# A change to a kernel

A Trainium2 kernel in raw Bass. Each change is traced through the code before it is run; then its result is given, and at the end why.

## The inputs

From the reference program:

~~~python
D_MODEL = 1024
BATCH = 1
SEQ = 128
DEPTH = 2
DEC_BATCH = 1
DEC_SEQ = 256
PAST_LEN = 128
GRID_W = 64
MOD_CHUNKS = 6
EPS = 1e-6
POOL_WIDTH = D_MODEL // 2
POOL_GROUPS = 4
POOL_GROUP_W = POOL_WIDTH // POOL_GROUPS
POOL_WINDOWS = (2, 4, 8, 16)
N_Q_HEADS = 8
N_KV_HEADS = 2
GQA_GROUP = N_Q_HEADS // N_KV_HEADS
HEAD_DIM = 64
ATTN_WIDTH = N_Q_HEADS * HEAD_DIM
KV_WIDTH = N_KV_HEADS * HEAD_DIM
WINDOW = 128
BLOCK = 128
ROPE_BASE = 10000.0
ATTN_SCALE = HEAD_DIM ** -0.5
SSD_HEADS = 16
SSD_HEADDIM = 64
SSD_INNER = SSD_HEADS * SSD_HEADDIM
SSD_GROUPS = 2
HEADS_PER_GROUP = SSD_HEADS // SSD_GROUPS
D_STATE = 128
CONV_W = 5
CHUNK = 128
CONV_CH = SSD_INNER + 2 * SSD_GROUPS * D_STATE
N_BRANCH = 3
D_FF = 4 * D_MODEL
IN_SIZES = (POOL_WIDTH, ATTN_WIDTH, KV_WIDTH, KV_WIDTH, SSD_INNER, CONV_CH, 2 * SSD_HEADS, N_BRANCH * D_MODEL)
IN_COLS = sum(IN_SIZES)
kernel_name = "hybrid_pool_swa_ssd_prefix_dit_step"
~~~

The reference program's inputs, by name, type and shape:

~~~text
x_prompt: float32 [1, 128, 1024]
x_sample: float32 [1, 256, 1024]
cache_k: float32 [1, 2, 128, 2, 64]
cache_v: float32 [1, 2, 128, 2, 64]
state_ssd: float32 [1, 2, 2, 16, 64, 128]
c: float32 [1, 1024]
c_ctx: float32 [1024]
w_mod: float32 [2, 1024, 6144]
b_mod: float32 [2, 6144]
norm1_g: float32 [2, 1024]
norm2_g: float32 [2, 1024]
w_in: float32 [2, 1024, 6944]
pool_w: float32 [2, 4, 128, 128]
pool_scale: float32 [2, 512]
w_pool_o: float32 [2, 512, 1024]
q_norm_g: float32 [2, 64]
k_norm_g: float32 [2, 64]
attn_sink: float32 [2, 8]
w_attn_o: float32 [2, 512, 1024]
conv_w: float32 [2, 5, 1536]
conv_b: float32 [2, 1536]
dt_bias: float32 [2, 2, 16]
a_log: float32 [2, 2, 16]
d_skip: float32 [2, 16]
ssd_norm_g: float32 [2, 1024]
w_ssd_o: float32 [2, 1024, 1024]
w_out: float32 [2, 1024, 1024]
w_mlp1: float32 [2, 1024, 4096]
w_mlp2: float32 [2, 4096, 1024]
~~~

## The kernel

This version passes the check below. Parts that the changes do not touch are left out, as marked.

~~~python
from contextlib import ExitStack
import numpy as np
import concourse.bass as bass
from concourse import mybir
F32 = mybir.dt.float32
F32R = mybir.dt.float32r
ALU = mybir.AluOpType
ACT = mybir.ActivationFunctionType
AX_X = mybir.AxisListType.X
P = 128
D = 1024
KT = D // P
DEPTH = 2
CTX = 128
LAT = 256
T = CTX + LAT
TT = T // P
EPS = 1e-6
HD = 64
NQ, NKV = 8, 2
NQK = NQ + NKV
# ... lines 22 to 25 left out
SH = 16
HG = 8
# ... lines 28 to 38 left out
PPW = 8 + CTX + 8 + LAT + 8
SEG = ((0, CTX), (CTX, T))
# ... lines 41 to 47 stand in the diff
    def run(l, name, n, first=0):
        return [(l, name, i) for i in range(first, first + n)]
# ... lines 50 to 55 left out
        fill = [u for name, n in POOL_FILL for u in run(l, name, n)]
# ... lines 57 to 118 left out
GATES = {"gpa": 0, "gpb": 1, "gaa": 2, "gab": 3, "gsa": 4, "gsb": 5}
GATED = {"poa": 0, "pob": 1, "aoa": 2, "aob": 3, "so": 4}
# ... lines 121 to 127 stand in the diff
def constants():
    out = np.zeros((P, CONST_COLS), np.float32)
    r = np.arange(P)
    def put(name, value):
        a, b = CONST[name]
        out[:value.shape[0], a:b] = value.reshape(value.shape[0], -1)
# ... lines 134 to 141 left out
    rope = np.zeros((P, 2, 2, HD), np.float32)
    for t in range(2):
        pos = t * P + r
        for half, at in enumerate((pos // GRID_W, pos % GRID_W)):
# ... lines 146 to 150 left out
    edge = np.zeros((P, 4, 2, 8), np.float32)
    for g, w in enumerate(WINDOWS):
        for i in range(8):
            edge[:, g, 0, i] = w / (min(i + w // 2, CTX) - max(i - w // 2, 0))
            at = CTX - 8 + i
# ... lines 156 to 161 stand in the diff
                  norm2_g, w_in, pool_w, pool_scale, w_pool_o, q_norm_g, k_norm_g, attn_sink, w_attn_o, conv_w,
                  conv_b, dt_bias, a_log, d_skip, ssd_norm_g, w_ssd_o, w_out, w_mlp1, w_mlp2,
                  y_prompt, y_sample, new_k, new_v, new_state):
    def rows(w):
# ... lines 166 to 184 left out
    with ExitStack() as ctx:
        def sb(name, shape, dt=F32):
            return ctx.enter_context(nc.sbuf_tensor(name, shape, dt))
# ... lines 188 to 190 left out
        def sem(name):
            return ctx.enter_context(nc.semaphore(name))
        slots = [sb_two_types(f"raw{i}", f"wlo{i}", [P, 1024]) for i in range(RAW)]
        raw, wlo = [r[:] for r, _ in slots], [w[:] for _, w in slots]
        whi = sb("whi", [P, WS, 1024], F32R)
        xT = sb("xT", [P, KT, T])
        def rows_of(name):
# ... lines 198 to 205 stand in the diff
        arena_g = sb("arena_g", [P, 4 * T + KT * T])
        arena_s = sb("arena_s", [P, 7680])
# ... lines 208 to 216 stand in the diff
        rows_b = sb("rows_b", [48, P])
        pcols = sb("pcol", [P, DEPTH, 148])
        pw = sb("pw", [P, 4, P])
        bcast = sb("bcast", [P, 216])
        kvc = sb("kvc", [P, 2, P])
        modcs = sb("modc", [P, DEPTH, 48, 2])
        coefs = sb("coef", [P, DEPTH, 2, KT, 2])
# ... lines 224 to 233 stand in the diff
        y_ps = ctx.enter_context(nc.psum_tensor("y_ps", [P, 2, 512], F32))
        aux = y_ps[:, 1, :]
        ybank = y_ps[:, 0, :]
        def const(name):
            a, b = CONST[name]
            return cst[:, a:b]
        ident, upper, lower, ones = const("ident"), const("upper"), const("lower"), const("ones")
# ... lines 241 to 246 stand in the diff
        modrow = arena_s[:, 4096 + 4 * PPW:4096 + 4 * PPW + 512]
        gate = [arena_g[:, k * T:(k + 1) * T] for k in range(4)]
        merged = arena_g[:, 4 * T:].rearrange("p (k t) -> p k t", k=KT)
# ... lines 250 to 252 left out
        ew = arena_s[:, 0:2048].rearrange("p (b h i) -> p b h i", b=2, h=HG)
# ... lines 254 to 262 left out
        pu = arena_s[:, 4096:4096 + 4 * PPW].rearrange("p (g t) -> p g t", g=4)
# ... lines 264 to 269 stand in the diff
            return (pcol[:, 0:60].rearrange("p (w j) -> p w j", w=CONV_W), pcol[:, 60:72], pcol[:, 72:80], pcol[:, 80:88],
# ... lines 271 to 273 left out
        (dtr, dtv, dta, dte, dtw, dtl, dtm, dtd, dtf, adt, acs, eac, etot, wdec) = [dts[:, i] for i in range(14)]
# ... lines 275 to 283 left out
        tri_ready, ctrans, csil_ready, c4_ready = (sem("tri_ready"), sem("ctrans"), sem("csil_ready"),
# ... lines 285 to 294 left out
        scores_ready, nbias_ready, probs_exp, sexp_ready, probs_ready = (sem("scores_ready"), sem("nbias_ready"),
                                                            sem("probs_exp"), sem("sexp_ready"), sem("probs_ready"))
# ... lines 297 to 299 left out
        cpad_ready, conv_ready, silu_ready, xtm_done, xtm_ready = (sem("cpad_ready"), sem("conv_ready"),
# ... lines 301 to 312 stand in the diff
        zs_ready, yz_ready, ysq_ready, yn_ready, ytrans, ssd_hi, ssd_ready = (sem("zs_ready"), sem("yz_ready"),
# ... lines 314 to 353 left out
        def tm_cols(i):
            return slice(i * P, (i + 1) * P)
        CV = ((0, P), (CTX + 2, CTX + 2 + P), (CTX + 2 + P, CVW))
        @block.sync
        def _(sp):
# ... lines 359 to 370 left out
            def wide(l, name, i, w, k0, c0):
                issue(l, name, i, w[k0:k0 + 256, c0:c0 + 512], 512)
# ... lines 373 to 495 left out
        def _(pe):
            pe.wait_ge(const_loaded, 48)
            nc.tensor.transpose(aux[:, 0:16], crow, ident[0:16, 0:16]).then_inc(ctrans, 1)
            pe.wait_ge(x_loaded, 32)
            for k in range(KT):
                if k >= 4:
                    pe.wait_ge(x_mlp, k - 3)
                for t in range(TT):
                    last = nc.tensor.transpose(bank[k % 4][:, tm_cols(t)], xbuf[:, t, tm_cols(k)], ident)
                last.then_inc(xtrans, 1)
# ... lines 506 to 512 stand in the diff
                    if before is not None:
                        signal, value = freed(before)
# ... lines 515 to 627 left out
                def scores(i):
# ... lines 629 to 632 left out
                    for h in range(2):
                        part = slice(64 * h, 64 * h + 64)
# ... lines 635 to 661 left out
                def pool_mix(g):
                    pe.wait_ge(pooled_ready, l * 4 + g + 1)
                    dst = claim((l, "pmix", g))
                    nc.tensor.matmul(dst[:, 0:CTX], pw[:, g, :], pu[:, g, 8:8 + CTX], start=True, stop=True,
                                     skip_group_check=True)
                    nc.tensor.matmul(dst[:, CTX:T], pw[:, g, :], pu[:, g, 16 + CTX:16 + T], start=True,
                                     stop=True, skip_group_check=True).then_inc(pmix_done, 1)
                fillers = [(name, i) for name, n in POOL_FILL + SSD_FILL for i in range(n)]
                filled = [0]
                def fill(n=1):
                    for _ in range(n):
                        name, i = fillers[filled[0]]
                        filled[0] += 1
                        if name in GATES:
                            gemm_cm(name, i, ahi, alo, 4 * (i % 2), i % 2 == 0, i % 2 == 1)
                            continue
                        if name == "poa" and i == 0:
                            pe.wait_ge(pmix_ready, l * 4 + 4)
                        if name == "aoa" and i == 0:
                            pe.wait_ge(attn_ready, l * 12 + 12)
                        gemm_cm(name, i, bhi, blo, 4 if name[0] == "a" else 0, True, True)
# ... lines 683 to 694 left out
                    pv(i)
                if l == 0:
# ... lines 697 to 702 stand in the diff
                        nc.tensor.matmul(aux[:, at:at + 16], tri[e], adt[:, at:at + 16], start=True, stop=True,
                                         skip_group_check=True)
                ins = nc.tensor.matmul(aux[:, 96:192], ones, adt, start=True, stop=True, skip_group_check=True)
                ins.then_inc(cum_done, 1)
                pe.wait_ge(decay_ready, l + 1)
# ... lines 708 to 731 stand in the diff
                    if e == 0:
# ... lines 733 to 739 left out
                for g in range(2):
# ... lines 741 to 750 left out
                    def yoff(n, t, e, s):
                        single(g, n)
                        a, b = CV[t]
                        nc.tensor.matmul(aux, bc_cm[:, 2 + g, a:b], st[:, s, :], start=True, stop=True).then_inc(aux_done, 1)
                    slot = SSD_SLOTS[g]
                    single(g, 0)
                    for t, (a, b) in enumerate(CV):
# ... lines 758 to 792 stand in the diff
                    fill(slot[9])
                    yoff(10, 1, 1, 3)
                    fill(slot[10])
# ... lines 796 to 802 left out
                    gemm_tm("z", i, 512)
# ... lines 804 to 810 stand in the diff
                    if k >= 4:
                        pe.wait_ge(ssd_ready, l * KT + k - 3)
                    for t in range(TT):
# ... lines 814 to 856 left out
            for k in range(KT):
                if k >= 4:
                    pe.wait_ge(out_staged, k - 3)
                for t in range(TT):
                    ins = nc.tensor.transpose(bank[k % 4][:, tm_cols(t)], xT[:, k, tm_cols(t)], ident)
                ins.then_inc(ytm_done, 1)
# ... lines 863 to 870 stand in the diff
            nc.scalar.activation(csil[:].rearrange("p v k -> p (v k)"), aux[:, 0:16], ACT.Silu).then_inc(csil_ready, 1)
# ... lines 872 to 876 left out
            def weights_to(end):
                while split[0] < end:
# ... lines 879 to 886 left out
                    nc.scalar.copy(dst, src).then_inc(hi_ready, 1)
                    split[0] += 1
            for l in range(DEPTH):
# ... lines 890 to 892 left out
                def done(name, i, m=None, of=l):
                    act.wait_ge(gemm_step, step_end(of, name, i, m))
                def squares(of, norm, k):
# ... lines 896 to 901 left out
                    nc.scalar.activation(tb[:, k % 2, 0:T], xT[:, k, :], ACT.Square).then_inc(sq_ready, 1)
# ... lines 903 to 939 left out
                for t in range(TT):
# ... lines 941 to 943 left out
                    nc.scalar.copy(val[:, t, :], src[:, 128:256]).then_inc(qkv_ready, 1)
                    nc.scalar.copy(dtr[:, t * 32:t * 32 + 32], src[:, 256:KVD_COLS]).then_inc(kvd_ready, 1)
                ahead("q", 3)
                for t in range(TT):
                    done("q", 3, t)
                    nc.scalar.copy(qk[:, t, 0:512], bank[BANKS[l, "q", t][0]][:]).then_inc(qkv_ready, 1)
                def conv_in(b):
                    ahead("xbc", 2 * b + 1)
                    for m in range(2):
# ... lines 953 to 958 left out
                        nc.scalar.copy(cpad[:, j % 2, 4 + CTX:4 + T], src[:, CTX:T]).then_inc(cpad_ready, 1)
                def conv_out(b):
                    for j in (2 * b, 2 * b + 1):
                        act.wait_ge(conv_ready, l * 12 + j + 1)
                        dst = tb[:, 2 + j % 2, 0:CVW] if j < 8 else bc_cm[:, j - 8, :]
                        nc.scalar.activation(dst, tb[:, 2 + j % 2, 0:CVW], ACT.Silu).then_inc(silu_ready, 1)
                def x_copies(b):
                    for j in (2 * b, 2 * b + 1):
# ... lines 967 to 969 left out
                        nc.scalar.copy(dst, src).then_inc(xtm_ready, 1)
                act.wait_ge(pads_zeroed, (l + 1) * 6)
                for b in range(6):
# ... lines 973 to 976 left out
                    if b == 0:
                        act.wait_ge(qkss_ready, l + 1)
                        nc.scalar.activation(rsq, ssq, ACT.Sqrt, bias=eps, scale=1.0 / HD).then_inc(qkroot_ready, 1)
                for b in range(2):
                    ahead("pool", 2 * b + 1)
                    for m in range(2):
                        done("pool", 2 * b + 1, m)
                        g = 2 * b + m
# ... lines 985 to 997 stand in the diff
                    nc.scalar.copy(kdup[:, n, :].rearrange("p (h a d) -> p h a d", h=2, a=2),
                                          src.rearrange("p (h d) -> p h d", h=2).unsqueeze(2).to_broadcast([P, 2, 2, 64]))\
                        .then_inc(kdup_ready, 1)
                for t in range(TT):
                    act.wait_ge(qkT_done, l * 5 + t + 1)
                    nc.scalar.copy(qT[:, :, tm_cols(t)], qkT_at[t].rearrange("p (h t) -> p h t", h=4)).then_inc(qkT_ready, 1)
                for kv in range(2):
                    act.wait_ge(qkT_done, l * 5 + 4 + kv)
                    nc.scalar.copy(kT[:, kv, :], qkT_at[3 + kv]).then_inc(qkT_ready, 1)
                def prob_exp(i):
# ... lines 1008 to 1012 left out
                    for h in range(2):
                        nc.scalar.activation(prob[:, h, 0:n], seg_ps[:, h, 0:n], ACT.Exp, bias=nbias[:, h:h + 1], scale=SCALE,
                                             accum_out=den[:, h:h + 1]).then_inc(probs_exp, 1)
                    act.wait_ge(sadd_ready, l * 12 + i + 1)
                    nc.scalar.activation(sexp, sadd, ACT.Exp).then_inc(sexp_ready, 1)
                def attn_round(i):
                    t, hp = i // 4, i % 4
                    act.wait_ge(pv_done, l * 12 + i + 1)
                    nc.scalar.copy(bhi[4 + hp][:, tm_cols(t)], ybank[:, 384:512]).then_inc(attn_hi, 1)
                def pool_round(g):
                    act.wait_ge(pmix_done, l * 4 + g + 1)
                    src = bank[BANKS[l, "pmix", g][0]]
                    nc.scalar.activation(bhi[g][:, :], src[:, 0:T], ACT.Copy, scale=pscol[:, g:g + 1]).then_inc(pmix_hi, 1)
# ... lines 1026 to 1045 left out
                def fill(n=1):
                    for _ in range(n):
                        name, i = filler[filled[0]]
                        filled[0] += 1
                        ahead(name, i)
                        if name in GATES and i % 2 == 1:
                            gate_rows(name, i)
                prob_exp(0)
                for i in range(12):
# ... lines 1055 to 1057 left out
                    nc.scalar.copy(probT[:, :, 0:n * P], y_ps[:, :, 0:n * P]).then_inc(pT_ready, 1)
                    if i < 11:
                        prob_exp(i + 1)
                    if 4 <= i < 8:
                        pool_round(i - 4)
# ... lines 1063 to 1068 stand in the diff
                nc.scalar.activation(etot, aux[:, 96:192], ACT.Exp).then_inc(acs_ready, 1)
# ... lines 1070 to 1080 stand in the diff
                    return signal
                for g in range(2):
                    def keep(n, dst, signal, value):
                        evac(g, n, dst, signal)
# ... lines 1085 to 1092 stand in the diff
                    keep(2, st[:, 1, :], st_ready, (l * 2 + g) * 2 + 2)
                    seg_exp(g, 2)
                    fill(slot[2])
# ... lines 1096 to 1118 left out
                for t in range(TT):
                    if t == 2:
                        act.wait_ge(ysq_ready, l * TT + 1)
# ... lines 1122 to 1125 left out
                act.wait_ge(ysq_ready, (l + 1) * TT)
                nc.scalar.activation(yrs, ysum, ACT.Sqrt, bias=eps, scale=1.0 / INNER).then_inc(yroot_ready, 1)
# ... lines 1128 to 1130 left out
                for k in range(KT):
                    act.wait_ge(ytrans, l * KT + k + 1)
                    spare = (seg_ps[:, 0, :], seg_ps[:, 1, :], ybank, aux)[k % 4]
                    nc.scalar.activation(ahi[k][:, :], spare[:, 0:T], ACT.Copy, scale=ssdcol[:, k:k + 1]).then_inc(ssd_hi, 1)
# ... lines 1135 to 1174 left out
        def _(dve):
# ... lines 1176 to 1180 left out
            def link(ins):
                linked[0] += 1
                ins.then_inc(dve_link, 1)
                dve.wait_ge(dve_link, linked[0])
# ... lines 1185 to 1194 left out
            for l in range(DEPTH):
# ... lines 1196 to 1199 left out
                def done(name, i, m=None):
                    dve.wait_ge(gemm_step, step_end(l, name, i, m))
# ... lines 1202 to 1256 left out
                def conv(b):
                    ahead("xbc", 2 * b + 1)
                    for j in (2 * b, 2 * b + 1):
# ... lines 1260 to 1266 left out
                        for w in range(1, CONV_W):
                            ins = nc.vector.scalar_tensor_tensor(row, src[:, w:w + CVW], convw[:, w, j:j + 1], row, ALU.mult, ALU.add)
# ... lines 1269 to 1271 left out
                def qk_norm():
                    dve.wait_ge(qksq_ready, l + 1)
                    heads = [P, TT, NQK, HD]
                    nc.vector.tensor_reduce(ssq, rtmp.rearrange("p t (h d) -> p t h d", d=HD), AX_X, ALU.add).then_inc(qkss_ready, 1)
# ... lines 1276 to 1281 left out
                    for t in range(TT):
                        nc.vector.tensor_tensor(qkh[:, t, 0:8], qkh[:, t, 0:8], qg.unsqueeze(1).to_broadcast([P, 8, HD]), ALU.mult)
                        ins = nc.vector.tensor_tensor(qkh[:, t, 8:10], qkh[:, t, 8:10], kg.unsqueeze(1).to_broadcast([P, 2, HD]),
# ... lines 1285 to 1287 left out
                def qk_rope():
                    qkh = qk.rearrange("p t (h d) -> p t h d", d=HD)
                    rt = rtmp.rearrange("p t (h d) -> p t h d", d=HD)
                    for t in (1, 2):
                        link(nc.vector.tensor_tensor(rt[:, 0], qkh[:, t], rope[:, t - 1, 0:1, :].to_broadcast([P, NQK, HD]), ALU.mult))
                        dve.wait_ge(qkrot_half, l * 4 + 2 * t)
                        ins = nc.vector.tensor_tensor(qkh[:, t], rt[:, 0], rt[:, t], ALU.add)
                        if t == 1:
                            link(ins)
                    ins.then_inc(qkrot_ready, 1)
                def softplus():
# ... lines 1299 to 1324 stand in the diff
                qk_rope()
# ... lines 1326 to 1330 left out
                def head_max(i):
# ... lines 1332 to 1338 left out
                    nc.vector.tensor_tensor(sadd, nbias, sink[:, 2 * hp:2 * hp + 2], ALU.add).then_inc(sadd_ready, 1)
# ... lines 1340 to 1347 left out
                def attn_rest(i):
                    t, hp = i // 4, i % 4
                    dve.wait_ge(attn_hi, l * 12 + i + 1)
                    nc.vector.tensor_tensor(blo[4 + hp][:, tm_cols(t)], ybank[:, 384:512], bhi[4 + hp][:, tm_cols(t)].bitcast(F32),
                                            ALU.subtract).then_inc(attn_ready, 1)
                def pooled(g):
                    dve.wait_ge(pwin_ready, l * 4 + g + 1)
                    a, b = 8, 16 + T
                    nc.vector.scalar_tensor_tensor(pu[:, g, a:b], pwin[:, g % 2, a:b], 1.0 / WINDOWS[g], pu[:, g, a:b],
                                                   ALU.mult, ALU.subtract).then_inc(pooled_ready, 1)
                def pool_rest(g):
                    dve.wait_ge(pmix_hi, l * 4 + g + 1)
                    nc.vector.scalar_tensor_tensor(blo[g][:, :], bank[BANKS[l, "pmix", g][0]][:, 0:T], pscol[:, g:g + 1],
                                                   bhi[g][:, :].bitcast(F32), ALU.mult, ALU.subtract).then_inc(pmix_ready, 1)
# ... lines 1362 to 1367 left out
                def fill(n=1):
                    for _ in range(n):
                        name, i = filler[filled[0]]
                        filled[0] += 1
                        ahead(name, i)
                        if name not in GATED:
                            continue
                        half, attn = name[2] == "b", name[0] == "a"
                        for m in range(2):
                            k = 4 * half + 2 * i + m
                            at = 8 * attn + k
                            done(name, i, m)
                            gated(k, at, (l, name, 2 * i + m), mtmp if attn else merged[:, k, :], gate[k % 4] if attn else merged[:, k, :])
                            if attn:
                                dve.wait_ge(gated_ready, l * 24 + at + 1)
                                link(nc.vector.tensor_tensor(merged[:, k, :], merged[:, k, :], mtmp, ALU.add))
# ... lines 1384 to 1386 left out
                for i in range(12):
# ... lines 1388 to 1395 left out
                    if i >= 8:
# ... lines 1397 to 1402 stand in the diff
                nc.vector.tensor_tensor(wdec, wdec, dta, ALU.mult).then_inc(wdec_ready, 1)
# ... lines 1404 to 1411 stand in the diff
                def heads(rows):
                    return rows.rearrange("p (h d) -> p h d", d=HD)
                def next_state(g, n, t, e, src, dst):
# ... lines 1415 to 1417 left out
                    nc.vector.tensor_tensor(st[:, dst, :], st[:, dst, :], aux, ALU.add).then_inc(aux_free, 1)
                def y_diag(g, t):
# ... lines 1420 to 1422 left out
                    nc.vector.tensor_tensor(xbuf[:, t, cols], xbuf[:, t, cols], ybank, ALU.add).then_inc(y_free, 1)
                    dve.wait_ge(y_free, (l * 2 + g) * 3 + t + 1)
                def y_off(g, n, t, e):
                    cols = slice(g * 512, g * 512 + 512)
                    dve.wait_ge(aux_done, (l * 2 + g) * 13 + n + 1)
                    nc.vector.tensor_tensor(heads(ytmp), heads(aux), per_head(eac, t, e, g), ALU.mult).then_inc(aux_free, 1)
                    dve.wait_ge(aux_free, (l * 2 + g) * 13 + n + 1)
                    link(nc.vector.tensor_tensor(xbuf[:, t, cols], xbuf[:, t, cols], ytmp, ALU.add))
                for g in range(2):
# ... lines 1432 to 1442 stand in the diff
                    fill(slot[2])
                    next_state(g, 3, 2, 1, 1, 3)
                    fill(slot[3])
# ... lines 1446 to 1474 left out
                for t in range(TT):
                    nc.vector.tensor_scalar(xbuf[:, t, :], xbuf[:, t, :], yrs[:, t:t + 1], None, ALU.mult).then_inc(yn_ready, 1)
                ahead("gsb", 3)
                for k in range(KT):
                    dve.wait_ge(ssd_hi, l * KT + k + 1)
                    spare = (seg_ps[:, 0, :], seg_ps[:, 1, :], ybank, aux)[k % 4]
                    nc.vector.scalar_tensor_tensor(alo[k][:, :], spare[:, 0:T], ssdcol[:, k:k + 1], ahi[k][:, :].bitcast(F32),
                                                   ALU.mult, ALU.subtract).then_inc(ssd_ready, 1)
# ... lines 1483 to 1493 left out
                def add_to_x(k, gain, psum, signal):
                    for v, (a, b) in enumerate(SEG):
                        ins = nc.vector.scalar_tensor_tensor(xT[:, k, a:b], psum[:, a:b], modc[:, gain + k, v:v + 1], xT[:, k, a:b],
# ... lines 1497 to 1505 left out
                for q in range(4):
                    for b in range(4):
                        ahead("mlp", 16 * q + 2 * b + 1)
                        for m in range(2):
# ... lines 1510 to 1516 left out
                            nc.vector.tensor_tensor(blo[k][:, :], row, bhi[k][:, :].bitcast(F32), ALU.subtract).then_inc(hid_ready, 1)
# ... lines 1518 to 1526 left out
        def _(pool):
            pool_links = [0]
            def link(ins):
                pool_links[0] += 1
                ins.then_inc(pool_link, 1)
                pool.wait_ge(pool_link, pool_links[0])
            for l in range(DEPTH):
                pool.wait_ge(qkv_ready, (l + 1) * 6)
                nc.gpsimd.tensor_tensor(rtmp, qk, qk, ALU.mult).then_inc(qksq_ready, 1)
                pool.wait_ge(qkn_ready, l + 1)
                for t in (1, 2):
# ... lines 1538 to 1540 left out
                    for j in range(2):
                        half = s[:, :, j, :].unsqueeze(1).to_broadcast([P, NQK, 2, 16])
# ... lines 1543 to 1545 left out
                for g in range(4):
# ... lines 1547 to 1557 left out
                    s = pwin[:, g % 2, :]
                    for a, b in ((8, 8 + CTX), (16 + CTX, 16 + T)):
# ... lines 1560 to 1565 stand in the diff
                    return nc.gpsimd.tensor_tensor(dst.rearrange("p (h d) -> p h d", d=HD),
                                                   xbuf[:, t, g * 512:g * 512 + 512].rearrange("p (h d) -> p h d", d=HD),
                                                   values[:, a:a + 8].unsqueeze(2).to_broadcast([P, HG, HD]), ALU.mult)
                def dtx_rows(g, t):
# ... lines 1570 to 1572 left out
                    weighted(dtx[:, 1, :], dta, g, t, 1).then_inc(dtx_ready, 1)
                def skip_rows(g, t):
                    pool.wait_ge(dtx_ready, (l * 2 + g) * 3 + t + 1)
                    pool.wait_ge(dtxd_ready, (l * 2 + g) * 4 + 4)
                    rows = xbuf[:, t, g * 512:g * 512 + 512].rearrange("p (h d) -> p h d", d=HD)
                    nc.gpsimd.tensor_tensor(rows, rows, dskip[:, g * 8:g * 8 + 8].unsqueeze(2).to_broadcast([P, HG, HD]), ALU.mult)\
                        .then_inc(xd_ready, 1)
                for g in range(2):
                    def to_end(buf, t, e, n):
# ... lines 1582 to 1595 stand in the diff
        "w_in", "pool_w", "pool_scale", "w_pool_o", "q_norm_g", "k_norm_g", "attn_sink", "w_attn_o", "conv_w", "conv_b",
# ... lines 1597 to 1613 left out
~~~

## The check

Each version is built for the chip and then run in the instruction-level simulator with its race detector on. The run must end, and the outputs must be finite and agree with the reference within bounds. A version can fail by a data race, a semaphore race, a deadlock, NaN or inf, wrong values, a read of memory that it has not written, or a refusal by the build. The simulator fills memory that was never written with NaN and refuses most reads of bytes that still belong to an earlier tile. The race detector takes semaphore waits and drains, with what follows from them, as order. Queue order serves between TensorE's matmuls and transposes, except in the row-tile case below; on another engine it does not order a compute instruction's write after an earlier compute instruction's read, whatever the distance. It also counts as data races, when nothing orders them, two engines on one PSUM bank and 32-partition quadrant, reads included; two matmuls from different row tiles of one tiling mode into one bank and quadrant; and two Pool instructions in which different Q7 cores both read or both write the same 16 partitions, the cores being counted from each operand's start partition. A wait on an engine's compute instruction covers its earlier compute instructions. Most reads of SBUF or PSUM bytes last written under another tensor's name are refused, padding included.

## Change 1, to the kernel above

~~~diff
--- before.py
+++ after.py
@@ -41,7 +41,7 @@
 STEPS_OF = {"mod1": 1, "mod2": 1, "kvd": 3, "q": 3, "z": 3}
 POOL_FILL = (("gpa", 4), ("gpb", 4), ("poa", 2), ("pob", 2))
 SSD_FILL = (("gaa", 4), ("aoa", 2), ("gab", 4), ("aob", 2), ("gsa", 4))
-SSD_SLOTS = ((1, 1, 1, 1, 0, 1, 1, 1, 1, 0, 0, 0, 0), (1, 1, 1, 1, 0, 1, 1, 1, 1, 0, 0, 0, 0))
+SSD_SLOTS = ((2, 1, 1, 1, 0, 1, 1, 1, 0, 0, 0, 0, 0), (1, 1, 1, 1, 0, 1, 1, 1, 1, 0, 0, 0, 0))
 MOD_LATE = 10
 MOD_AT = {16 * q + j: 7 * q + j // 2 for q in range(4) for j in range(1, 15, 2)}
 def unit_order():
@@ -121,7 +121,7 @@
 CONST = {}
 _c = 0
 for _name, _n in (("ident", P), ("upper", P), ("lower", P), ("ones", P), ("mask1", P), ("mask2", P),
-                  ("rope", 2 * 2 * HD), ("edge", 4 * 16), ("comb", 16), ("eps", 1)):
+                  ("rope", 2 * 2 * HD), ("edge", 4 * 16), ("comb", 16), ("eps", 1), ("slot", 10)):
     CONST[_name] = (_c, _c + _n)
     _c += _n
 CONST_COLS = _c
@@ -156,6 +156,9 @@
             edge[:, g, 1, i] = w / (min(at + w // 2, CTX) - max(at - w // 2, 0))
     put("edge", edge)
     put("eps", np.full((P, 1), EPS, np.float32))
+    kinds = np.zeros((6, 8), np.float32)
+    kinds[:, 0:4] = ((1, -1, -1, 1), (0, 1, 0, -1), (0, 0, 1, 1), (1, 1, 0, 0), (1, 1, 0, 0), (0, 0, 1, 1))
+    put("slot", np.concatenate([kinds[:, r % 32 // 4].T, (r[:, None] % 4 == np.arange(4)[None, :]).astype(np.float32)], 1))
     put("comb", np.tile(np.kron(np.eye(8), [[1, 0], [0, 1], [1, 0], [0, 1]]), (4, 1)).astype(np.float32))
     return out
 def backbone_step(nc, consts, x_prompt, x_sample, cache_k, cache_v, state_ssd, c, c_ctx, w_mod, b_mod, norm1_g,
@@ -198,8 +201,8 @@
             t = sb(name, [P, KT, T], F32R)
             return [t[:, k, :] for k in range(KT)]
         ahi, alo = rows_of("ahi"), rows_of("alo")
-        bhi = rows_of("bhi")
-        blo = [sb(f"blo{k}", [P, T], F32R)[:] for k in range(4)]
+        bhi_all, blo_low = sb("bhi", [P, KT, T], F32R), sb("blo", [P, 4, T], F32R)
+        bhi, blo = [bhi_all[:, k, :] for k in range(KT)], [blo_low[:, k, :] for k in range(4)]
         gate2_blo = [sb_two_types(f"gate2_{k}", f"blo{k}", [P, T]) for k in range(4, 8)]
         gate2 = [g[:] for g, _ in gate2_blo]
         blo += [lo[:] for _, lo in gate2_blo]
@@ -208,9 +211,8 @@
         xbuf = sb("xbuf", [P, TT, INNER])
         bc_cm = sb("bc_cm", [P, 4, CVW])
         b_tm = sb("b_tm", [P, TT, 2 * P])
-        cbs = sb("cbs", [P, TT, P])
+        cbs = sb("cbs", [P, 2, TT, P])
         cst = sb("cst", [P, CONST_COLS])
-        tri_r = sb("tri_r", [P, 2, P], F32R)
         mask_r = sb("mask_r", [P, 3, P], F32R)
         tb = sb("tb", [P, 4, 392])
         rows_a = sb("rows_a", [100, P])
@@ -224,10 +226,6 @@
         csil = sb("csil", [P, 2, KT])
         c4 = sb("c4", [P, KT * 60])
         dts = sb("dts", [P, 14, TT * 2 * SH])
-        adt_hi = sb("adt_hi", [P, TT * 2 * SH], F32R)
-        adt_lo = sb("adt_lo", [P, TT * 2 * SH], F32R)
-        nadt_hi = sb("nadt_hi", [P, TT * 2 * SH], F32R)
-        nadt_lo = sb("nadt_lo", [P, TT * 2 * SH], F32R)
         small = sb("small", [P, 112])
         bank = [ctx.enter_context(nc.psum_tensor(f"bank{i}", [P, 512], F32)) for i in range(4)]
         seg_ps = ctx.enter_context(nc.psum_tensor("seg_ps", [P, 2, 512], F32))
@@ -241,6 +239,8 @@
         rope = const("rope").rearrange("p (t s d) -> p t s d", t=2, s=2)
         edge = const("edge").rearrange("p (g e i) -> p g e i", g=4, e=2)
         comb, eps = const("comb"), const("eps")
+        hi_part, full_part, keep_row, unit_row, keep_col, unit_col = (const("slot")[:, i:i + 1] for i in range(6))
+        own_head = const("slot")[:, 6:10]
         tri = (upper, lower)
         qkT_at = (seg_ps[:, 0, :], seg_ps[:, 1, :], ybank, aux, seg_ps[:, 0, :])
         crow = arena_s[0:16, 0:P]
@@ -264,6 +264,12 @@
         pwin = arena_s[:, 4096 + 4 * PPW:4096 + 6 * PPW].rearrange("p (g t) -> p g t", g=2)
         cpad = arena_s[:, 6544:6544 + 2 * CPW].rearrange("p (j t) -> p j t", j=2)
         mtmp = tb[:, 2, 0:T]
+        acs_hi = bhi_all[:, 2:4, :].rearrange("p k t -> p (k t)")
+        acs_col = bhi_all[:, 2:4, :].rearrange("p k t -> p (k t)").rearrange("p (i n) -> p i n", n=P)
+        acs_row = bhi_all[:, 0:2, :].rearrange("p k t -> p (k t)")
+        adt_slots = tb[:].rearrange("p a b -> p (a b)")[:, 0:6 * P]
+        acs_part = tb[:].rearrange("p a b -> p (a b)")[:, 784:784 + 6 * P]
+        spread = blo_low[:].rearrange("p k t -> p (k t)")[:, 0:8 * P].rearrange("p (b h i) -> p b h i", b=2, h=4)
         ytmp = tb[:].rearrange("p a b -> p (a b)")[:, 0:512]
         def columns(l):
             pcol = pcols[:, l, :]
@@ -301,12 +307,15 @@
                                                    sem("silu_ready"), sem("xtm_done"), sem("xtm_ready"))
         pu_ready, pooled_ready, pmix_done, pmix_hi, pmix_ready = (sem("pu_ready"), sem("pooled_ready"),
                                                    sem("pmix_done"), sem("pmix_hi"), sem("pmix_ready"))
+        acsT_done, acsT_ready, rows_ready, spread_ready = (sem("acsT_done"), sem("acsT_ready"), sem("rows_ready"),
+                                                           sem("spread_ready"))
         dt_step, dt_act, adt_ready, cum_done, acs_ready, rem_ready, decay_ready, wdec_ready = (
             sem("dt_step"), sem("dt_act"), sem("adt_ready"), sem("cum_done"), sem("acs_ready"), sem("rem_ready"),
             sem("decay_ready"), sem("wdec_ready"))
         aux_done, aux_free = sem("aux_done"), sem("aux_free")
         cbm_ready, dtxd_ready, dtx_ready, xd_ready = sem("cbm_ready"), sem("dtxd_ready"), sem("dtx_ready"), sem("xd_ready")
         st_ready, stT_ready = sem("st_ready"), sem("stT_ready")
+        seg_taken = sem("seg_taken")
         seg_done, exp_ready, w_ready, ydiag_done, y_free = (sem("seg_done"), sem("exp_ready"), sem("w_ready"),
                                                             sem("ydiag_done"), sem("y_free"))
         state_loaded, state_staged, state_out = sem("state_loaded"), sem("state_staged"), sem("state_out")
@@ -506,7 +515,7 @@
             pe.wait_ge(x_mlp, KT)
             pe.wait_ge(csil_ready, 1)
             pe.wait_ge(c4_ready, 2)
-            pe.wait_ge(tri_ready, 4)
+            pe.wait_ge(tri_ready, 3)
             for l in range(DEPTH):
                 def claim(tile):
                     b, before = BANKS[tile]
@@ -697,6 +706,11 @@
                     mod_columns(0, 1)
                 pe.wait_ge(modc_ready, l * 2 + 2)
                 pe.wait_ge(adt_ready, l + 1)
+                pe.wait_ge(probs_exp, l * 24 + 24)
+                for i in range(6):
+                    ins = nc.tensor.matmul(seg_ps[:, i // 4, tm_cols(i % 4)], adt_slots[:, tm_cols(i)], tri[i % 2], start=True, stop=True,
+                                           skip_group_check=True)
+                ins.then_inc(acsT_done, 1)
                 for t in range(TT):
                     for e in range(2):
                         at = t * 32 + e * 16
@@ -708,24 +722,14 @@
                 def single(g, n):
                     if n or g:
                         pe.wait_ge(aux_free, (l * 2 + g) * 13 + n)
-                def seg(g, i, t, e):
+                def seg(g, i):
                     if i or g:
-                        pe.wait_ge(exp_ready, (l * 2 + g) * 6 + i)
-                    if i == 0 and g == 0:
-                        pe.wait_ge(probs_exp, l * 24 + 24)
-                    m = tri_r[:, e, :]
+                        pe.wait_ge(seg_taken, (l * 2 + g) * 6 + i)
+                    pe.wait_ge(spread_ready, (l * 2 + g) * 6 + i + 1)
                     for half in range(2):
-                        a = t * 32 + e * 16 + g * 8 + half * 4
-                        dst = seg_ps[:, half, :].rearrange("p (h i) -> p h i", h=4)
-                        nc.tensor.matmul(dst, mask_r[:, 0, :], mask_r[:, 2 - e, :].unsqueeze(1).to_broadcast([P, 4, P]),
-                                         start=True, stop=False, skip_group_check=True)
-                        for part in (nadt_hi, nadt_lo):
-                            nc.tensor.matmul(dst, m, part[:, a:a + 4].unsqueeze(2).to_broadcast([P, 4, P]), start=False,
-                                             stop=False, skip_group_check=True)
-                        for h in range(4):
-                            for n, part in enumerate((adt_hi, adt_lo)):
-                                ins = nc.tensor.matmul(dst[:, h], part[:, a + h:a + h + 1].to_broadcast([P, P]), m,
-                                                       start=False, stop=h == 3 and n == 1, skip_group_check=True)
+                        part = slice(64 * g + 32 * half, 64 * g + 32 * half + 32)
+                        ins = nc.tensor.matmul(seg_ps[:, half, :], acs_row[part, tm_cols(i)],
+                                               spread[part, i % 2].rearrange("p h i -> p (h i)"), start=True, stop=True)
                     ins.then_inc(seg_done, 1)
                 def ydiag(g, t, e):
                     pe.wait_ge(w_ready, (l * 2 + g) * 6 + 2 * t + e + 1)
@@ -758,35 +762,35 @@
                         ins = nc.tensor.matmul(aux[:, tm_cols(t)], bc_cm[:, g, a:b], bc_cm[:, 2 + g, a:b], start=True, stop=True,
                                                skip_group_check=True)
                     ins.then_inc(aux_done, 1)
-                    seg(g, 0, 0, 0)
                     fill(slot[0])
+                    seg(g, 0)
                     pe.wait_ge(state_loaded, (l * 2 + g + 1) * 32)
                     transposes4(1, stage[:, 1])
-                    seg(g, 1, 0, 1)
+                    seg(g, 1)
                     fill(slot[1])
                     transposes4(2, stage[:, 2])
                     ydiag(g, 0, 0)
-                    seg(g, 2, 1, 0)
+                    seg(g, 2)
                     fill(slot[2])
                     ydiag(g, 0, 1)
                     state_sum(3, 2)
                     fill(slot[3])
                     state_sum(4, 1)
-                    seg(g, 3, 1, 1)
+                    seg(g, 3)
                     fill(slot[4])
                     state_sum(5, 0)
                     ydiag(g, 1, 0)
                     fill(slot[5])
                     pe.wait_ge(stT_ready, (l * 2 + g) * 2 + 1)
                     transposes4(6, stage[:, 0])
-                    seg(g, 4, 2, 0)
+                    seg(g, 4)
                     fill(slot[6])
                     ydiag(g, 1, 1)
                     state_sum(7, 0)
                     fill(slot[7])
                     pe.wait_ge(stT_ready, (l * 2 + g) * 2 + 2)
                     transposes4(8, stage[:, 0])
-                    seg(g, 5, 2, 1)
+                    seg(g, 5)
                     fill(slot[8])
                     ydiag(g, 2, 0)
                     yoff(9, 1, 0, 0)
@@ -804,7 +808,7 @@
                 for i in range(4):
                     gemm_cm("gsb", i, ahi, alo, 4 * (i % 2), i % 2 == 0, i % 2 == 1)
                 pe.wait_ge(yn_ready, l * TT + TT)
-                pe.wait_ge(exp_ready, (l + 1) * 12)
+                pe.wait_ge(seg_taken, (l + 1) * 12)
                 pe.wait_ge(aux_free, (l + 1) * 26)
                 spare = (seg_ps[:, 0, :], seg_ps[:, 1, :], ybank, aux)
                 for k in range(KT):
@@ -863,8 +867,6 @@
         @block.scalar
         def _(act):
             act.wait_ge(const_loaded, 48)
-            nc.scalar.copy(tri_r[:], cst[:, CONST["upper"][0]:CONST["lower"][1]].rearrange("p (s n) -> p s n", s=2))\
-                .then_inc(tri_ready, 1)
             for n, name in enumerate(("ident", "mask1", "mask2")):
                 nc.scalar.copy(mask_r[:, n, :], const(name)).then_inc(tri_ready, 1)
             act.wait_ge(ctrans, 1)
@@ -985,13 +987,11 @@
                         src = bank[BANKS[l, "pool", g][0]]
                         nc.scalar.copy(pu[:, g, 8:8 + CTX], src[:, 0:CTX])
                         nc.scalar.copy(pu[:, g, 16 + CTX:16 + T], src[:, CTX:T]).then_inc(pu_ready, 1)
-                act.wait_ge(dt_step, l * 5 + 2)
+                act.wait_ge(dt_step, l * 3 + 2)
                 nc.scalar.activation(dte, dta, ACT.Exp, scale=-1.0).then_inc(dt_act, 1)
                 nc.scalar.activation(dtf[:, 0:32], alog, ACT.Exp).then_inc(dt_act, 1)
-                act.wait_ge(dt_step, l * 5 + 3)
+                act.wait_ge(dt_step, l * 3 + 3)
                 nc.scalar.activation(dtl, dtw, ACT.Ln).then_inc(dt_act, 1)
-                act.wait_ge(dt_step, l * 5 + 5)
-                nc.scalar.copy(adt_hi[:], adt).then_inc(dt_act, 1)
                 act.wait_ge(qkrot_ready, l + 1)
                 act.wait_ge(param_loaded, (l + 1) * 9 * 16)
                 for n, src in enumerate((qk[:, 1, 512:640], qk[:, 2, 512:640], kvc[:, 0, :], qk[:, 0, 512:640])):
@@ -1063,6 +1063,11 @@
                     attn_round(i)
                 if l == 0:
                     mod_rows(0, 1)
+                act.wait_ge(acsT_done, l + 1)
+                done("pob", 1)
+                acsT = seg_ps[:].rearrange("p b n -> p (b n)")[:, 0:6 * P]
+                nc.scalar.copy(acs_hi, acsT).then_inc(acsT_ready, 1)
+                nc.scalar.activation(acs_part, acsT, ACT.Copy, scale=full_part).then_inc(acsT_ready, 1)
                 act.wait_ge(cum_done, l + 1)
                 nc.scalar.copy(acs, aux[:, 0:96]).then_inc(acs_ready, 1)
                 nc.scalar.activation(eac, aux[:, 0:96], ACT.Exp).then_inc(acs_ready, 1)
@@ -1070,11 +1075,14 @@
                 act.wait_ge(rem_ready, l + 1)
                 nc.scalar.activation(wdec, dtm, ACT.Exp).then_inc(decay_ready, 1)
                 def seg_exp(g, i):
-                    act.wait_ge(seg_done, (l * 2 + g) * 6 + i + 1)
+                    n = (l * 2 + g) * 6 + i + 1
+                    act.wait_ge(seg_done, n)
                     if i >= 2 or g:
                         act.wait_ge(ydiag_done, (l * 2 + g) * 6 + i - 1)
-                    nc.scalar.activation(ew[:, i % 2].rearrange("p h i -> p (h i)"), seg_ps[:].rearrange("p b n -> p (b n)"),
-                                         ACT.Exp).then_inc(exp_ready, 1)
+                    rows = ew[:, i % 2].rearrange("p h i -> p (h i)")
+                    nc.scalar.activation(rows, seg_ps[:].rearrange("p b n -> p (b n)"), ACT.Relu, scale=-1.0).then_inc(seg_taken, 1)
+                    act.wait_ge(seg_taken, n)
+                    nc.scalar.activation(rows, rows, ACT.Exp, scale=-1.0).then_inc(exp_ready, 1)
                 def evac(g, n, dst, signal):
                     act.wait_ge(aux_done, (l * 2 + g) * 13 + n + 1)
                     nc.scalar.copy(dst, aux).then_inc(signal, 1)
@@ -1085,8 +1093,8 @@
                         act.wait_ge(signal, value)
                         act.sem_inc(aux_free, 1)
                     slot = SSD_SLOTS[g]
+                    fill(slot[0])
                     seg_exp(g, 0)
-                    fill(slot[0])
                     keep(1, st[:, 0, :], st_ready, (l * 2 + g) * 2 + 1)
                     seg_exp(g, 1)
                     fill(slot[1])
@@ -1299,26 +1307,22 @@
                     by_t = lambda v: v.rearrange("p (t h) -> p t h", t=TT)
                     wide = lambda v: v.unsqueeze(1).to_broadcast([P, TT, 2 * SH])
                     nc.vector.tensor_tensor(by_t(dtv), by_t(dtr), wide(dtb), ALU.add).then_inc(dt_step, 1)
-                    dve.wait_ge(dt_step, l * 5 + 1)
+                    dve.wait_ge(dt_step, l * 3 + 1)
                     nc.vector.scalar_tensor_tensor(dta, dtv, -1.0, dtv, ALU.mult, ALU.max).then_inc(dt_step, 1)
-                    dve.wait_ge(dt_act, l * 4 + 1)
+                    dve.wait_ge(dt_act, l * 3 + 1)
                     nc.vector.tensor_scalar(dtw, dte, 1.0, None, ALU.add).then_inc(dt_step, 1)
-                    dve.wait_ge(dt_step, l * 5 + 3)
+                    dve.wait_ge(dt_step, l * 3 + 3)
                     link(nc.vector.tensor_scalar(dtm, dtw, 1.0, None, ALU.is_equal))
                     link(nc.vector.scalar_tensor_tensor(dtd, dtw, -1.0, dtm, ALU.add, ALU.add))
                     link(nc.vector.reciprocal(dtd, dtd))
-                    dve.wait_ge(dt_act, l * 4 + 3)
+                    dve.wait_ge(dt_act, l * 3 + 3)
                     link(nc.vector.tensor_tensor(dtl, dtl, dtd, ALU.mult))
                     link(nc.vector.tensor_tensor(dtl, dtl, dtm, ALU.add))
                     link(nc.vector.tensor_tensor(dtl, dtl, dte, ALU.mult))
-                    nc.vector.scalar_tensor_tensor(dta, dtv, 0.0, dtl, ALU.max, ALU.add).then_inc(dt_step, 1)
-                    dve.wait_ge(dt_step, l * 5 + 4)
-                    nc.vector.scalar_tensor_tensor(by_t(adt), by_t(dta), -1.0, wide(dtf[:, 0:32]), ALU.mult, ALU.mult)\
-                        .then_inc(dt_step, 1)
-                    dve.wait_ge(dt_act, l * 4 + 4)
-                    link(nc.vector.tensor_tensor(adt_lo[:], adt, adt_hi[:].bitcast(F32), ALU.subtract))
-                    nc.vector.tensor_scalar(nadt_hi[:], adt_hi[:].bitcast(F32), -1.0, None, ALU.mult)
-                    nc.vector.tensor_scalar(nadt_lo[:], adt_lo[:].bitcast(F32), -1.0, None, ALU.mult).then_inc(adt_ready, 1)
+                    link(nc.vector.scalar_tensor_tensor(dta, dtv, 0.0, dtl, ALU.max, ALU.add))
+                    link(nc.vector.scalar_tensor_tensor(by_t(adt), by_t(dta), -1.0, wide(dtf[:, 0:32]), ALU.mult, ALU.mult))
+                    nc.vector.tensor_copy(adt_slots.rearrange("p (i s h) -> p i s h", s=8, h=4), adt.rearrange("p (i h) -> p i h", h=4)
+                                          .unsqueeze(2).to_broadcast([P, 24, 8, 4])).then_inc(adt_ready, 1)
                 conv(0)
                 qk_norm()
                 conv(1)
@@ -1397,6 +1401,11 @@
                         fill()
                 if l == 0:
                     modulation(0, 1)
+                dve.wait_ge(acsT_ready, l * 2 + 2)
+                link(nc.vector.scalar_tensor_tensor(acs_row, acs_hi.bitcast(F32), hi_part, acs_part, ALU.mult, ALU.add))
+                nc.vector.tensor_scalar(acs_hi, acs_row.bitcast(F32), keep_col, unit_col, ALU.mult, ALU.add).then_inc(rows_ready, 1)
+                dve.wait_ge(rows_ready, l * 2 + 1)
+                nc.vector.tensor_scalar(acs_row, acs_row.bitcast(F32), keep_row, unit_row, ALU.mult, ALU.add).then_inc(rows_ready, 1)
                 dve.wait_ge(acs_ready, l * 3 + 3)
                 nc.vector.tensor_tensor(dtm, aux[:, 96:192], acs, ALU.subtract).then_inc(rem_ready, 1)
                 dve.wait_ge(decay_ready, l + 1)
@@ -1404,8 +1413,8 @@
                 def weigh(g, i):
                     t, e = i // 2, i % 2
                     dve.wait_ge(exp_ready, (l * 2 + g) * 6 + i + 1)
-                    nc.vector.scalar_tensor_tensor(ew[:, e], ew[:, e], 1.0, cbs[:, t, :].unsqueeze(1).to_broadcast([P, HG, P]),
-                                                   ALU.min, ALU.mult).then_inc(w_ready, 1)
+                    nc.vector.tensor_tensor(ew[:, e], ew[:, e], cbs[:, e, t, :].unsqueeze(1).to_broadcast([P, HG, P]), ALU.mult)\
+                        .then_inc(w_ready, 1)
                 def per_head(values, t, e, g):
                     a = t * 32 + e * 16 + g * 8
                     return values[:, a:a + 8].unsqueeze(2).to_broadcast([P, HG, HD])
@@ -1432,11 +1441,14 @@
                     dve.wait_ge(aux_done, (l * 2 + g) * 13 + 1)
                     if g:
                         dve.wait_ge(w_ready, (l * 2 + g) * 6)
-                    nc.vector.tensor_copy(cbs[:].rearrange("p t n -> p (t n)"), aux[:, 0:T]).then_inc(aux_free, 1)
+                    for e in range(2):
+                        ins = nc.vector.tensor_tensor(cbs[:, e], aux[:, 0:T].rearrange("p (t n) -> p t n", t=TT),
+                                                      tri[e].unsqueeze(1).to_broadcast([P, TT, P]), ALU.mult)
+                    ins.then_inc(aux_free, 1)
                     dve.wait_ge(aux_free, (l * 2 + g) * 13 + 1)
                     slot = SSD_SLOTS[g]
+                    fill(slot[0])
                     weigh(g, 0)
-                    fill(slot[0])
                     weigh(g, 1)
                     fill(slot[1])
                     weigh(g, 2)
@@ -1560,6 +1572,14 @@
                         ends = s[:, a:b].rearrange("p (e i) -> p e i", i=8)[:, ::(b - a) // 8 - 1, :]
                         ins = nc.gpsimd.tensor_tensor(ends, ends, edge[:, g], ALU.mult)
                     ins.then_inc(pwin_ready, 1)
+                def spread_rows(g, i):
+                    if i >= 2 or g:
+                        pool.wait_ge(seg_done, (l * 2 + g) * 6 + i - 1)
+                    nc.gpsimd.tensor_tensor(spread[:, i % 2], acs_col[:, i, :].bitcast(F32).unsqueeze(1).to_broadcast([P, 4, P]),
+                                            own_head.unsqueeze(2).to_broadcast([P, 4, P]), ALU.mult).then_inc(spread_ready, 1)
+                pool.wait_ge(rows_ready, l * 2 + 2)
+                spread_rows(0, 0)
+                spread_rows(0, 1)
                 pool.wait_ge(wdec_ready, l + 1)
                 def weighted(dst, values, g, t, e):
                     a = t * 32 + e * 16 + g * 8
@@ -1582,14 +1602,21 @@
                         if n is not None:
                             pool.wait_ge(aux_done, (l * 2 + g) * 13 + n)
                         weighted(dtxd[:, buf, :], wdec, g, t, e).then_inc(dtxd_ready, 1)
+                    if g:
+                        spread_rows(g, 0)
+                        spread_rows(g, 1)
                     dtx_rows(g, 0)
+                    spread_rows(g, 2)
                     to_end(0, 2, 1, None if g == 0 else -13 + 6)
                     to_end(1, 1, 0, None if g == 0 else -13 + 8)
+                    spread_rows(g, 3)
                     to_end(0, 0, 0, 4)
                     to_end(1, 0, 1, 5)
                     skip_rows(g, 0)
+                    spread_rows(g, 4)
                     dtx_rows(g, 1)
                     skip_rows(g, 1)
+                    spread_rows(g, 5)
                     dtx_rows(g, 2)
                     skip_rows(g, 2)
 _INS = ["x_prompt", "x_sample", "cache_k", "cache_v", "state_ssd", "c", "c_ctx", "w_mod", "b_mod", "norm1_g", "norm2_g",
~~~

### Trace

1. The hunks in order.
 - `SSD_SLOTS[0]` moves one fill from slot 8 to slot 0.
 - `CONST` gains "slot", 10 columns, filled from `kinds` and a head selector.
 - `blo` 0 to 3 become one tensor; `bhi`, already one through `rows_of`, is now also kept whole as `bhi_all`. `cbs` gains a direction axis. `tri_r` and the four adt splits go.
 - New views: `acs_hi`/`acs_col` (bhi 2:4), `acs_row` (bhi 0:2), `adt_slots` and `acs_part` (tb), `spread` (blo).
 - New semaphores: `acsT_done`, `acsT_ready`, `rows_ready`, `spread_ready`, `seg_taken`. `tri_ready` drops to 3, `dt_step` to 3 and `dt_act` to 3 per layer.
 - PE: six matmuls into `seg_ps`; `seg` becomes two 32-row matmuls; `fill(slot[0])` moves before the first segment on PE, ACT and DVE.
 - ACT: copies of `acsT`; Relu then Exp. DVE: row building, masked `cbs`, plain multiply. Pool: `spread_rows`.

2. Fill counts. Group 0 gives 2+1+1+1+0+1+1+1 = 8 and group 1 gives 8. `SSD_FILL` holds 4+2+4+2+4 = 16, so the lists still match. `aoa` 0 moves to slot 3. Its gates come from `gaa` 3, now in slot 2, and all engines share the list. `unit_order` is partly left out.

3. Constants. `kinds` is 6 by 8, and `kinds[:, r % 32 // 4].T` is 128 by 6; with four head columns it is 128 by 10, as declared. Row r has kind s = r%32//4 and head r%4. Net SBUF use falls: `cbs` adds 1536 bytes and "slot" 40, while 1024 + 4*384 = 2560 go.

4. Layout. `adt_slots` has column i*32 + s*4 + h, with i running over (t, e, g, half), 24 values. That is 768 columns, and chunk 2t+e starts at 128(2t+e). Within a chunk, `64 * g + 32 * half` selects the right 32 rows. The six outputs fill flat columns 0..767 of `seg_ps`: four in bank 0, two in bank 1. Each has start=True on disjoint columns and accumulates nothing, so cleared bits cost nothing.

5. Arithmetic. After `hi_part`/`full_part`, the kinds hold hi, full-hi, -hi, hi-full and zeros.
 - The column form keeps kinds 0 and 1 and puts 1 in kinds 2 and 3.
 - The row form puts 1 in kinds 0 and 1 and keeps -hi, -lo.
 - With `own_head`, the product is hi[i]+lo[i]-hi[j]-lo[j] for head h, the same difference the removed matmuls built.
 - Kinds 4 to 7 contribute 0*0.

6. Is the mask replaced correctly? `Relu` with scale -1 gives max(-seg, 0), and Exp with scale -1 gives min(exp(seg), 1), never infinite. `cbs` at [j, i] is B_j·C_i times `tri[e]`. `upper` keeps j<=i for the forward sum and `lower` the reverse, judging by their use in the cumulative sums. The bodies of `mask1`, `mask2`, `upper` and `lower` are left out, so diagonal equality cannot be read; an inclusive cumulative sum is consistent with a kept diagonal.

7. Semaphore counts in softplus. `dt_step` is raised by dtv, dta and dtw: 3 per layer, with waits l*3+1, +2, +3. `dt_act` is raised by dte, dtf and dtl: 3, with waits l*3+1 and l*3+3. The former waits between `dta`, `adt` and the copy are replaced by `link`, which waits on completion. `tri_ready` gets three copies and a wait for 3.

8. tb overlaps. `adt_slots` ends at 768 and `acs_part` spans 784..1551 of 1568.
 - `mtmp` starts at 784. It is first written in the attention fills, after the linked `scalar_tensor_tensor` that reads `acs_part`.
 - `ytmp` covers 0..511. DVE writes it after `acsT_ready`, which follows `acsT_done`, so PE has finished reading.
 - Conv rows lie in tb 2 and 3. ACT's last Silu read of tb 3 precedes its write of `acs_part`; is that ordered? PE waits `probs_exp` at l*24+24, a later ACT instruction, then signals `acsT_done`, for which ACT waits. That covers the read.
 - Other users of tb 0 and 1 between softplus and `acsT` are not visible.

9. bhi and blo overlaps. `acs_hi` overwrites bhi 2 and 3, which pob reads; `done("pob", 1)` closes that, and DVE's later write of bhi 0 and 1 inherits it through `acsT_ready`. `spread` uses 1024 of blo's 1536 columns, written after `rows_ready`, later still. `aoa` and `aob` use offset 4, rows 4 to 7, which are disjoint.

10. DVE rows. The first op is linked. The second reads `acs_row` and raises `rows_ready`; `dve.wait_ge(rows_ready, l * 2 + 1)` holds the in-place third, so no write passes the read. Pool waits l*2+2. PE reads `acs_row` only behind `spread_ready`, which implies it.

11. `spread` slots. For i=2, g=0, Pool waits seg_done>=1, the last reader of slot 0. For g=1, i=0 it waits for 5, segment 4, slot 0. For i=5 it waits base+4, segment 3, slot 1. For l=1, g=0 the `rows_ready` chain covers the previous layer.

12. `seg_ps`. The first `acsT` matmul follows `probs_exp`. Segment 0 follows `spread_ready`, hence both ACT reads. Segment n waits `seg_taken` n, raised by the Relu, the only reader. The two halves sit in row tiles 64g and 64g+32, but in different banks. Between groups the row tile changes on the same bank; the wait for 6 on `seg_taken` orders it. The Trainium skill lists row starts 0/32/64/96, so 96 is legal. The final spare transposes wait `seg_taken` 12(l+1).

13. `ew`. The Relu waits on `ydiag_done` for the slot's earlier reader; the in-place Exp waits `seg_taken` n; DVE waits `exp_ready`. `cbs` for g=1 waits `w_ready` 6 more; for l=1, g=0, order comes through ydiag. Its two writes are covered by the `aux_free` wait, and each has one PSUM input.

14. Deadlock by hand, g=0. Pool does spreads 0 and 1, dtx 0, then spread 2 (seg_done 1), to_end twice, spread 3 (seg_done 2), then to_end with aux_done 4 and 5.
 - PE reaches state_sum 4 before segment 3, and segment 3 needs spread 3, already made.
 - Spread 4 needs seg_done 3 and stands before dtx 1, which ydiag(1,0) needs after segment 3.
 - Spread 5 needs seg_done 4, before segment 5.
 - For g=1, spread 1 needs seg_done 6, which PE reaches without group 1.
 - The moved first fill stands at the same place on three engines. No cycle shows.

15. Operands. Pool works in SBUF only, all from partition 0. F32R outputs are written by ACT, DVE and Pool before PE reads them, under the names bhi and blo. Patterns have at most three free dimensions.

16. Forecast: no fault found. The riskiest new access is the reuse of bhi and blo for the rows, closed by `done("pob", 1)` together with `rows_ready`. Residual risk lies in unseen tb users, the masks' diagonal and the builder's handling of row start 96.

Verdict before the run: it passes the check (chance of passing: 80 in 100).

### Result

The version passed the check. It also gave the right result on a Trainium2 chip.

## Why change 1 passed

A near version produced NaN or inf:

~~~text
NonfiniteError: dt.float32@seg_ps_set:[[1024, 128], [1, 1024]]_acted has 1510 nonfinite elements, 1.15203857421875%
~~~

From that version to this one (the hunks that bear on the fault; 3 others are left out):

~~~diff
--- before.py
+++ after.py
@@ -1075,9 +1076,12 @@
                 nc.scalar.activation(wdec, dtm, ACT.Exp).then_inc(decay_ready, 1)
                 def seg_exp(g, i):
-                    act.wait_ge(seg_done, (l * 2 + g) * 6 + i + 1)
+                    n = (l * 2 + g) * 6 + i + 1
+                    act.wait_ge(seg_done, n)
                     if i >= 2 or g:
                         act.wait_ge(ydiag_done, (l * 2 + g) * 6 + i - 1)
-                    nc.scalar.activation(ew[:, i % 2].rearrange("p h i -> p (h i)"), seg_ps[:].rearrange("p b n -> p (b n)"),
-                                         ACT.Exp).then_inc(exp_ready, 1)
+                    rows = ew[:, i % 2].rearrange("p h i -> p (h i)")
+                    nc.scalar.activation(rows, seg_ps[:].rearrange("p b n -> p (b n)"), ACT.Relu, scale=-1.0).then_inc(seg_taken, 1)
+                    act.wait_ge(seg_taken, n)
+                    nc.scalar.activation(rows, rows, ACT.Exp, scale=-1.0).then_inc(exp_ready, 1)
                 def evac(g, n, dst, signal):
                     act.wait_ge(aux_done, (l * 2 + g) * 13 + n + 1)
@@ -1410,6 +1414,6 @@
                     t, e = i // 2, i % 2
                     dve.wait_ge(exp_ready, (l * 2 + g) * 6 + i + 1)
-                    nc.vector.scalar_tensor_tensor(ew[:, e], ew[:, e], 1.0, cbs[:, e, t, :].unsqueeze(1).to_broadcast([P, HG, P]),
-                                                   ALU.min, ALU.mult).then_inc(w_ready, 1)
+                    nc.vector.tensor_tensor(ew[:, e], ew[:, e], cbs[:, e, t, :].unsqueeze(1).to_broadcast([P, HG, P]), ALU.mult)\
+                        .then_inc(w_ready, 1)
                 def per_head(values, t, e, g):
                     a = t * 32 + e * 16 + g * 8
~~~

The change drops the additive mask from the segment matmuls. `seg_ps` now holds the bare difference of cumulative sums, so on the side that `tri[e]` is to zero it can be large and positive.

The near version ran `ACT.Exp` straight on that PSUM tile. The message reports 1510 nonfinite elements for an access it names `seg_ps_set`…`_acted`, and among the printed ACT instructions only this Exp reads all 1024 columns of `seg_ps` at once. There `ALU.min` with 1.0 came only afterwards, on DVE, once the Exp had already produced the nonfinite values. In the kernel before the change the same order of Exp and min stood, but the `mask_r` matmul put a mask into the sum first.

What keeps this version right is `ACT.Relu, scale=-1.0` followed by `nc.scalar.activation(rows, rows, ACT.Exp, scale=-1.0)`: the argument of Exp is never above 0, so the result is at most 1. The multiply by `cbs`, now masked by `tri[e]`, then removes the wrong side with finite factors.

The second ACT instruction works in place and waits `seg_taken` n, and PE reuses `seg_ps` on `seg_taken`, raised by its only reader. The deciding rule, clamp before the exponential, comes from the code and the message.

The trace in hindsight. Step 6 decided it: `max(-seg, 0)` before Exp, "never infinite". Step 12 closed the reuse of `seg_ps`, step 13 the in-place Exp.

Step 15 says "Patterns have at most three free dimensions." The copy into `adt_slots` is viewed as `p i s h`, which is three free dimensions, so that holds; no printed new operand exceeds it.

Steps 6 and 8 rested on left-out lines: the bodies of the masks and the other users of `tb` 0 and 1. Step 2 rested partly on `unit_order`, and its "Its gates come from `gaa` 3" does not follow from the printed lines: `aoa` 0 reads `gate[0]` and `gate[1]`, `gate_rows` is called for `gaa` 1 and 3, and its body is left out. Both units stand before `aoa` 0 in the list, so the conclusion is the same. The pass settles for the simulator the triangles' diagonal, the unseen `tb` users and row start 96; the reported chip run gave the right result too.

To carry over. When a mask moves from before an exponential to a multiply after it, check that the argument is bounded before the exponential; a minimum taken afterwards comes too late, since the message here names the exponential's own result.
